# A change to a kernel

A Trainium2 kernel in raw Bass. Each change is traced through the code before it is run; then its result is given, and at the end why.

## The inputs

From the reference program:

~~~python
D_MODEL = 2048
BATCH = 1
SEQ = 256
DEPTH = 2
GRID_W = 64
HEAD_DIM = 128
A_HEADS = 8
A_KV_HEADS = 2
B_HEADS = 4
B_Q_LORA = 512
B_KV_LORA = 256
B_NOPE = 128
B_ROPE = 64
B_V = 128
C_HEADS = 4
WIN_ROWS = 8
WIN_COLS = 16
D_MIX = A_HEADS * HEAD_DIM + B_HEADS * B_V + C_HEADS * HEAD_DIM
Q_BLOCK = 128
ROPE_THETA = 10000.0
NORM_EPS = 1e-6
IN_SPLITS = (
    A_HEADS * HEAD_DIM,
    A_KV_HEADS * HEAD_DIM,
    A_KV_HEADS * HEAD_DIM,
    A_HEADS * HEAD_DIM,
    B_Q_LORA,
    B_KV_LORA,
    B_ROPE,
    B_HEADS * B_V,
    C_HEADS * HEAD_DIM,
    C_HEADS * HEAD_DIM,
    C_HEADS * HEAD_DIM,
    C_HEADS * HEAD_DIM,
)
D_IN = sum(IN_SPLITS)
DEPTH_2 = 1
MIX_WIDTH = D_MODEL
NSA_HEAD_DIM = 64
NSA_HEADS = (MIX_WIDTH // 2) // NSA_HEAD_DIM
NSA_KV_HEADS = max(1, NSA_HEADS // 4)
NSA_GROUP = NSA_HEADS // NSA_KV_HEADS
NSA_WIDTH = NSA_HEADS * NSA_HEAD_DIM
NSA_KV_WIDTH = NSA_KV_HEADS * NSA_HEAD_DIM
CMP_LEN = 32
CMP_STRIDE = 16
CMP_HIDDEN = 128
EPS = 1e-6
def setup_inputs(seed=0):
    out = dict(first_inputs(seed))
    for name, value in second_inputs(seed + 1).items():
        if name != "x":
            out[name + "_2"] = value
    return out
def setup_inputs(seed=0):
    import zlib
    import numpy as np
    out = dict(_drawn_inputs(seed))
    spreads = {}
    factors = {'b_q_norm': 2.673,
     'b_ada_2': 7.85,
     'g_norm_mix_2': 8.0,
     'g_norm_ffn_2': 26.553,
     'g_norm_final_2': 8.058,
     'cmp_pe_k_2': 8.0,
     'cmp_pe_v_2': 43.693,
     'cmp_k_w1_2': 3.299,
     'cmp_k_w2_2': 3.147,
     'g_nsa_out_2': 64.0,
     'g_ret_out_2': 8.0,
     'peer_u_2': 2.669}
    for name, (base, spread) in spreads.items():
        noise = np.random.default_rng([zlib.crc32(name.encode()), seed]).standard_normal(out[name].shape)
        drawn = base * np.exp(spread * noise) if base else spread * noise
        out[name] = __import__('jax').numpy.asarray(drawn.astype(out[name].dtype))
    for name, factor in factors.items():
        out[name] = (out[name] * factor).astype(out[name].dtype)
    return out
~~~

## The kernel

This version passes the check below. Parts that the changes do not touch are left out, as marked.

~~~python
from contextlib import ExitStack
import numpy as np
import concourse.bass as bass
from concourse import mybir
P = 128
F32 = mybir.dt.float32
F32R = mybir.dt.float32r
F16 = mybir.dt.float16
U32 = mybir.dt.uint32
ALU = mybir.AluOpType
ACT = mybir.ActivationFunctionType
AX = mybir.AxisListType.X
SEQ, DM = 256, 2048
T = SEQ // P
KD = DM // P
LAYERS = 2
# ... lines 17 to 24 left out
PEER_HEADS, KEYS, TOPK = 8, 128, 16
PAIRS = PEER_HEADS * TOPK
MODS = 6
R = 4
UNIT = 2048
# ... lines 30 to 37 left out
G_EXP = G_WQ + WQ_G
PARTS = 4
PART = KEYS // PARTS
PART_G = PART // R
EXPERT_ORDER = ("U0", "U1", "V0", "U2", "V1", "U3", "V2", "V3")
G_OF = {name: G_EXP + i * PART_G for i, name in enumerate(EXPERT_ORDER)}
HALVED = "V2"
PASS_G = PART_G // 2
# ... lines 46 to 64 left out
GATE_CHUNKS = 16
C_Q, C_K, FM_C = 16, 20, 24
V_S, V_W, V_R, TM2_W = 0, 256, 512, 1536
NQ, KC, VC, KS, KW, RQ, RK, RG, FM2_C = 0, 8, 10, 12, 14, 16, 24, 32, 40
# ... lines 69 to 104 left out
        self.eng, self.sem, self.base, self.n = eng, sem, 0, 0
# ... lines 106 to 120 left out
def block(nc, stream, ada, cond, small, const1, const2, decays, keys, nbr_bias, g_post, g_final, x, out):
    ctx = ExitStack()
    def sb(name, shape, dt=F32):
        return ctx.enter_context(nc.sbuf_tensor(name, shape, dt))
    def sem(name):
        return ctx.enter_context(nc.semaphore(name))
    with ctx:
        X = sb("X", [P, T, DM])
        ring = sb("ring", [P, R, UNIT])
# ... lines 130 to 152 left out
        hh, hl = hhl[:, :, 0, :], hhl[:, :, 1, :]
        wh, wl = sb("wh", [P, 2, UNIT], F32R), sb("wl", [P, 2, UNIT], F32R)
        act_e = [sb("act0", [P, PART, SEQ]), sb("act1", [P, PART, SEQ])]
        ps = ctx.enter_context(nc.psum_tensor("ps", [P, 8, 512], F32))
# ... lines 157 to 222 left out
        score = area(0, T, 16, KEYS, buf=flat[1])
# ... lines 224 to 234 left out
        route = area(1536, 3, T, PAIRS, buf=table)
# ... lines 236 to 257 left out
        w_ready = [sem(f"w_ready{s}") for s in range(R)]
        unit_done = sem("unit_done")
# ... lines 260 to 267 left out
        tm_free, fm_free = sem("tm_free"), sem("fm_free")
        half_done, shaped, act_passed = sem("half_done"), sem("shaped"), sem("act_passed")
# ... lines 270 to 289 left out
        n_pt, n_pv, n_out = sem("n_pt"), sem("n_pv"), sem("n_out")
        n_read, vown_done, ot2_done = sem("n_read"), sem("vown_done"), sem("ot2_done")
        rss_done, rrs_done, r_normed = sem("rss_done"), sem("rrs_done"), sem("r_normed")
        r_ready = sem("r_ready")
# ... lines 294 to 303 stand in the diff
        g2_full, g2_done = sem("g2_full"), sem("g2_done")
        y_used = sem("y_used")
        gfin_ready = sem("gfin_ready")
        frs_done, fss_done, out_done = sem("frs_done"), sem("fss_done"), sem("out_done")
        fin_ready = sem("fin_ready")
        TM_N = TM_G + WO_G
        N_TM2 = LAYERS * TM_N
        N_WO2 = N_TM2 + TM2_G
# ... lines 312 to 318 stand in the diff
            sp.dma_start(ring[:, 0, :], stream[0]).then_inc(w_ready[0], 16)
            sp.dma_start(SM[:, :], small).then_inc(loaded, 16)
            sp.dma_start(X[:, :, :], x.rearrange("b (t p) d -> p (b t) d", p=P)).then_inc(loaded, 16)
            sp.dma_start(crow, cond.rearrange("p (a b) -> p a b", a=2)).then_inc(cond_ready, 16)
            for s in range(1, R):
                sp.dma_start(ring[:, s, :], stream[s]).then_inc(w_ready[s], 16)
            with sp.Fori(1, GROUPS) as g:
                for s in range(R):
                    sp.wait_ge(lo_done, g * R + (s + 1 - R))
                    sp.dma_start(ring[:, s, :], stream[g * R + s]).then_inc(w_ready[s], 16)
            sp.wait_ge(unit_done, G_OF["V3"] * R)
# ... lines 330 to 335 left out
        def _(pe):
            mm = pe.matmul
            def unit(g, s):
                pe.wait_ge(w_ready[s], 16 * (g + 1))
            def settle():
                pe.sem_inc(pe_passed, 1)
            def keep_awake(n, bank):
                for _ in range(n):
                    mm(ps[:, bank, 0:P], ident, ident, start=True, stop=True)
            def split(g, c):
                pe.wait_ge(lo_done, g * R + (c + 1))
            def operand_part(use, part):
                pe.wait_ge(hl_done, use * 4 + (part + 1))
                settle()
            def norm_part(l, part):
                pe.wait_ge(nl_done, l * 8 + 2 * (part + 1))
                settle()
            def rows_group(g, n, pair, cols=512, use=None, layer=None, after_first=None, place=(0, 1, 2, 3)):
                pe.wait_ge(tm_free, n + 1)
                for s in range(R):
                    if use is not None:
                        operand_part(use, s)
                    if layer is not None:
                        norm_part(layer, s)
                    split(g, s)
                    for t in range(T):
                        tok = slice(t * P, (t + 1) * P)
                        for kk in range(4):
                            w, k = slice(kk * 512, kk * 512 + cols), 4 * place[s] + kk
                            first, end = s == 0 and kk == 0, s == R - 1 and kk == 3
                            o = ps[:, 2 * pair + t, 0:cols]
                            mm(o, hh[:, k, tok], wh[:, s % 2, w], start=first, stop=False)
                            mm(o, hh[:, k, tok], wl[:, s % 2, w], start=False, stop=False)
                            last = mm(o, hl[:, k, tok], wh[:, s % 2, w], start=False, stop=end)
# ... lines 370 to 379 stand in the diff
                    mm(ps[:, 4 + c, :], wh[:, c % 2, w], hhl[:, k, :, :].rearrange("p a b -> p (a b)"), start=(k == 0), stop=False,
# ... lines 381 to 396 stand in the diff
                    if b % 2 == 0:
                        pe.wait_ge(xn_done, i * 8 + (b + 2))
                    for kk in range(2):
# ... lines 400 to 405 left out
            with pe.Fori(0, LAYERS) as l:
# ... lines 407 to 409 left out
                for p, cols in ((0, 512), (1, TM_END)):
                    rows_group(l * LAYER_G + (TM_G - 2 + p), l * TM_N + (TM_G - 2 + p), p, cols)
                with pe.Fori(0, FM_G) as i:
                    for c in range(R):
                        up(l * LAYER_G + i + TM_G, c, l * FM_C + i * R + c)
                pe.wait_ge(qk_ready, 2 * (l + 1))
                pe.wait_ge(fm_free, (l + 1) * FM_C + R)
                for b in range(5):
                    for half in range(2):
# ... lines 419 to 458 left out
                last.then_inc(unit_done, 1)
# ... lines 460 to 464 left out
                last.then_inc(unit_done, 1)
# ... lines 466 to 476 left out
                last.then_inc(unit_done, 1)
# ... lines 478 to 485 left out
                last.then_inc(unit_done, 1)
# ... lines 487 to 542 left out
            pe.wait_ge(fm_free, N_WQ + 1)
            for w in range(2):
                pe.wait_ge(cin_done, w + 1)
                if w == 1:
                    pe.wait_ge(fm_free, N_WQ + R)
                for u in range(2):
# ... lines 549 to 552 left out
                    last.then_inc(unit_done, 1)
            pe.wait_ge(hid_done, 1)
            mm(ps[:, 5, 0:4 * NCMP], c2("w2k"), hid[:, 0:4 * NCMP], start=True, stop=True).then_inc(kc_full, 1)
# ... lines 556 to 567 left out
            def nscores(i):
                g, br = i // 2, i % 2
                for r in range(4):
                    c, half = nsa_chunk(4 * g + r)
# ... lines 572 to 664 left out
            def gate_row(j, bank):
                for k in range(KD):
                    last = mm(ps[:, bank + k // 4, (k % 4) * P:(k % 4 + 1) * P],
                              mod[:, j * KD + k:j * KD + k + 1].to_broadcast([P, P]), ident, start=True, stop=True)
                return last
            for i in range(WO_G):
                rows_group(G_WO2 + i, N_WO2 + i, i % 2, use=None if i else LAYERS + 1, after_first=None if i else retained_rows)
# ... lines 672 to 676 left out
            keep_awake(24, 0)
            prenorm(LAYERS + 1, 4)
            def batch(n, b, bank):
                pe.wait_ge(hot_done, n + 1)
                for j in range(BATCH):
                    at = (j % 4) * TOKEN_COLS
                    last = mm(ps[:, bank + j // 4, at:at + GATE_PARTS * PART], hot1[:, b, j, :],
                              hot2[:, b, :, j, :], start=True, stop=True)
                last.then_inc(g_full, 1)
            def up_quarter(q):
                g0, n0 = G_OF[f"U{q}"], N_U + q * PART
# ... lines 688 to 700 stand in the diff
                    tok = slice(t * P, (t + 1) * P)
                    passes = [(stage_h, wh), (stage_h, wl), (stage_l, wh)]
                    for j, (lhs, rhs) in enumerate(passes):
                        for d in range(4):
                            last = mm(ps[:, 4 * t + d, :], lhs[:, c % 2, tok], rhs[:, c % 2, d * 512:(d + 1) * 512],
                                      start=first and j == 0, stop=last_unit and j == 2, skip_group_check=True)
                last.then_inc(unit_done, 1)
            def down_quarter(q):
                pe.wait_ge(g_used, (q + 1) * PART)
                pe.wait_ge(fm_free, N_U + min(q + 2, PARTS) * PART + R)
                if q == PARTS - 1:
                    pe.wait_ge(y_used, 2 * PARTS)
                g0 = G_OF[f"V{q}"]
                for c in range(R):
                    down(g0, c, c == 0, False)
                with pe.Fori(g0 + 1, g0 + PART_G - 1) as g:
                    for c in range(R):
                        down(g, c, False, False)
                for c in range(R):
                    down(g0 + PART_G - 1, c, False, c == R - 1)
            def down_half_unit(g, c, p, first, last_unit):
# ... lines 722 to 731 left out
                last.then_inc(unit_done, 1)
            def down_halves(q):
                pe.wait_ge(g_used, (q + 1) * PART)
                pe.wait_ge(fm_free, N_U + PARTS * PART + R)
                for p in range(2):
                    g0, n0 = G_OF[HALVED] + p * PASS_G, (q + 1) * PART + p * PASS_G * R
                    if p:
                        pe.wait_ge(g_used, n0)
                        pe.wait_ge(y_used, 2 * q + 2)
                    def slots(i, first, end):
                        for c in range(R):
                            batch(i * R + (n0 + c), c % 2, 4 * (c % 2) + 2 * (1 - p))
                            down_half_unit(i + g0, c, p, first and c == 0, end and c == R - 1)
                    slots(0, True, False)
                    with pe.Fori(1, PASS_G - 1) as i:
                        slots(i, False, False)
                    slots(PASS_G - 1, False, True)
            for j in range(WQ_G * R):
                up(G_WQ + j // R, j % R, N_WQ + j, use=None if j else LAYERS + 2)
            pe.wait_ge(fm_free, N_U + R)
            pe.wait_ge(keys_ready, 16)
            for t in range(T):
# ... lines 754 to 765 stand in the diff
                    last = pe.transpose(ps[:, a, t * P:(t + 1) * P], route[:, a, t, :], ident)
            last.then_inc(rt_full, 1)
            up_quarter(1)
            down_quarter(0)
# ... lines 770 to 775 left out
        def _(act):
            def f(o, i, func, **kw):
                return nc.scalar.activation(o, i, func, **kw)
            def square_sums(i):
                act.wait_ge(x_done, T * i + 1)
                f(Xn[:, 0, :], X[:, 0, :], ACT.Square, accum_out=ss2[:, 0:1]).then_inc(sq_done, 1)
                for half in range(2):
                    act.wait_ge(x_half if half == 0 else x_done, i + 1 if half == 0 else T * i + 2)
                    cols = slice(half * (DM // 2), (half + 1) * (DM // 2))
                    f(Xn[:, 1, cols], X[:, 1, cols], ACT.Square, accum_out=xs[:, half:half + 1]).then_inc(sq_done, 1)
            def prenorm(i, use, scale, shift, first=0):
                for part in range(4):
# ... lines 788 to 793 left out
                    act.wait_ge(ht_act, KD * (use - LAYERS) // 4 + 2 * (part + 1))
                    act.wait_ge(ht_dve, KD * (use - LAYERS) // 4 + 2 * (part + 1))
                    f(hh[:, 4 * part:4 * part + 4, :], hT[:, 4 * part:4 * part + 4, :], ACT.Copy).then_inc(hh_done, 1)
            def quarters(src):
                return [src[:, 4 * part:4 * part + 4, :] for part in range(4)]
            def high_operand(parts):
                for part in range(4):
                    f(hh[:, 4 * part:4 * part + 4, :], parts[part], ACT.Copy).then_inc(hh_done, 1)
            def high(g, c, free=False, cols=512):
                act.wait_ge(w_ready[c], 16 * (g + 1))
# ... lines 804 to 809 stand in the diff
                for c in range(R):
                    next_high(g, c, free and c == 0, cols if c < R - 1 else after)
                rows_out(dst, g, col, pair, cols)
# ... lines 813 to 826 stand in the diff
            def shape(dst, n, chunk, func):
                act.wait_ge(fm_free, n + (R + 1))
                act.sem_inc(act_passed, 1)
                f(dst[:, chunk, :], dst[:, chunk, :], func).then_inc(shaped, 1)
            high(0, 0, True).then_inc(hi_done, 1)
# ... lines 832 to 834 left out
            with act.Fori(0, LAYERS) as l:
                square_sums(l)
                for b in range(8):
                    act.wait_ge(ht_full, l * 8 + (b + 1))
                    if b == 4:
                        next_high(l * LAYER_G, 0, True)
                    for k in (2 * b, 2 * b + 1):
                        ins = f(hh[:, k, :], ps[:, b, (k % 2) * SEQ:(k % 2 + 1) * SEQ], ACT.Copy, scale=gcol[:, k:k + 1])
                    ins.then_inc(nh_done, 1)
                for c in range(1, R):
                    next_high(l * LAYER_G, c)
# ... lines 846 to 859 left out
                for b in range(0, 5, 2):
                    act.wait_ge(tr_full, 8 * l + (b + 1))
                    f(qkT[:, 2 * b:2 * b + 2, :], ps[:, b, :], ACT.Copy).then_inc(tr_done, 1)
# ... lines 863 to 876 left out
                act.wait_ge(unit_done, gl * R + 1)
                f(qnT, ps[:, 4:6, :], ACT.Copy).then_inc(lat_done, 1)
                act.wait_ge(unit_done, gl * R + 3)
                f(knT, ps[:, 4:6, :], ACT.Copy).then_inc(lat_done, 1)
                act.wait_ge(unit_done, gl * R + 4)
                f(vB, ps[:, 6:8, :], ACT.Copy).then_inc(lat_done, 1)
                act.sem_inc(hi_done, R)
                gw0 = l * LAYER_G + (TM_G + FM_G + LAT_G)
                def high_heads(part):
                    at = 4 * PLACE[part]
                    f(hh[:, at:at + 4, :], OT[:, 4 * part:4 * part + 4, :], ACT.Copy).then_inc(hh_done, 1)
                for j in range(ROUNDS):
                    if j < ROUNDS - 2:
                        act.wait_ge(t_full, ROUNDS * l + (j + 1))
                        f(probT[j % 2], ps[:, 4:6, :], ACT.Copy).then_inc(pt_done, 1)
                        exps(j + 2)
                    if j == 2:
                        high(gw0, 0).then_inc(hi_done, 1)
# ... lines 895 to 902 left out
                f(probT[1], ps[:, 4:6, :], ACT.Copy).then_inc(pt_done, 1)
# ... lines 904 to 918 left out
                act.wait_ge(unit_done, g * R + R)
# ... lines 920 to 948 left out
            act.wait_ge(unit_done, G_CMP * R + 2)
            f(hid[:, 0:4 * NCMP], ps[:, 4, 0:4 * NCMP], ACT.Gelu_apprx_tanh).then_inc(hid_done, 1)
            act.wait_ge(unit_done, G_CMP * R + 4)
            f(hid_heads, ps[:, 7, 0:4 * NCMP].rearrange("p (q n) -> p q n", q=4).unsqueeze(2).to_broadcast([P, 4, 8, NCMP]),
              ACT.Gelu_apprx_tanh).then_inc(hid_done, 1)
            act.sem_inc(hi_done, R)
            act.wait_ge(cs_done, 1)
            f(cprob, cprob, ACT.Exp).then_inc(ce_done, 1)
# ... lines 957 to 974 left out
            for i in range(8):
                act.wait_ge(n_t, i + 1)
                f(nprobT_flat[:, 0:8 * P], ps[:, 4:6, :], ACT.Copy).then_inc(n_pt, 1)
# ... lines 978 to 994 left out
            def high_part(part, src):
                f(hh[:, 4 * part:4 * part + 4, :], src, ACT.Copy).then_inc(hh_done, 1)
            act.wait_ge(n_full, 8)
            high(G_WO2, 0).then_inc(hi_done, 1)
# ... lines 999 to 1015 left out
            for i in range(WO_G):
                for c in range(R):
                    if i or c > 1:
                        next_high(G_WO2 + i, c)
                    if i == 1 and c == 0:
                        act.wait_ge(g1_full, 1)
                        act.wait_ge(hl_done, (LAYERS + 2) * 4)
                        f(grow.rearrange("p (a b) -> p a b", a=4), ps[:, 4:8, :], ACT.Copy).then_inc(grow_done, 1)
# ... lines 1024 to 1036 left out
            def high_v(g, c, q):
                high(g, c)
                chunk = (g - G_OF[f"V{q}"]) * R + c
                f(stage_h[:, c % 2, :], act_e[q % 2][:, chunk, :], ACT.Copy).then_inc(hi_done, 1)
            def high_pair(g, c, chunk):
                high(g, c)
                f(pairs[c % 2][:, 0, :, :], act_e[0][:, bass.ds(chunk, 2), :], ACT.Copy).then_inc(hi_done, 1)
            def down_halves(q):
                for p in range(2):
                    g0 = G_OF[HALVED] + p * PASS_G
                    with act.Fori(0, PASS_G - 1) as i:
# ... lines 1048 to 1053 left out
                    else:
                        high(G_OF["V3"], 0)
                        act.wait_ge(g_used, PARTS * PART)
                        f(stage_h[:, 0, :], act_e[1][:, 0, :], ACT.Copy).then_inc(hi_done, 1)
                        act.wait_ge(x_done, T * (LAYERS + 5))
                    act.wait_ge(unit_done, (g0 + PASS_G) * R)
                    f(ysum2[:, 0, :], ps[:, 2 * p:2 * p + 2, :], ACT.Copy).then_inc(y_used, 1)
# ... lines 1061 to 1063 left out
            def up_quarter(q):
                g0, dst = G_OF[f"U{q}"], act_e[q % 2]
                if q > 1:
                    act.wait_ge(unit_done, g0 * R)
# ... lines 1068 to 1081 stand in the diff
                        if c:
                            half_out(dst, g0, c - 1, c - 1)
                        if c > 1:
                            shape(dst, n0 + c - 2, c - 2, ACT.Gelu_apprx_tanh)
                    with act.Fori(1, PART_G - 1) as i:
                        for c in range(R):
                            next_high(i + g0, c)
                            half_out(dst, i + (g0 + (c - 1) // R), (c - 1) % R, i * R + (c - 1))
                            shape(dst, i * R + (n0 + c - 2), i * R + (c - 2), ACT.Gelu_apprx_tanh)
                    for c in range(R - 1):
                        high(g, c + 1).then_inc(hi_done, 1)
                        half_out(dst, g + (c - 1) // R, (c - 1) % R, chunk + c - 1)
# ... lines 1094 to 1103 stand in the diff
                else:
                    high(g + 1, 0)
# ... lines 1106 to 1112 stand in the diff
                    half_out(dst, g, R - 1, PART - 1)
                    for j in (PART - 2, PART - 1):
                        shape(dst, n0 + j, j, ACT.Gelu_apprx_tanh)
            def down_quarter(q):
                g0 = G_OF[f"V{q}"]
                with act.Fori(g0, g0 + PART_G - 1) as g:
                    down_slots(g, q)
                g = g0 + PART_G - 1
                for c in range(R - 1):
                    high_v(g, c + 1, q)
                if q < PARTS - 2:
                    high(g + 1, 0).then_inc(hi_done, 1)
            for j in range(WQ_G * R):
                next_high(G_WQ + j // R, j % R)
                if j:
                    half_out(qP, G_WQ + (j - 1) // R, (j - 1) % R, j - 1)
            half_out(qP, G_WQ + WQ_G - 1, R - 1, WQ_G * R - 1)
            act.wait_ge(sc_full, 1)
            f(score[:, 0], ps[:, 0:4, :], ACT.Copy).then_inc(sc_done, 1)
            up_quarter(0)
            act.wait_ge(routed, T)
# ... lines 1134 to 1140 left out
            act.wait_ge(unit_done, GROUPS * R)
            f(ysum[1][:, 0, :], ps[:, 0:4, :], ACT.Copy).then_inc(y_used, 1)
# ... lines 1143 to 1146 left out
        def _(pool):
            steps = Steps(pool, pool_step)
            pl = nc.gpsimd
            def rsqrt(parts, mean, out_ap, signal):
# ... lines 1151 to 1154 left out
                pl.tensor_tensor(out_ap, mean, power[:, 0:mean.shape[-1]], ALU.pow).then_inc(signal, 1)
            def rstd_of(i, wait_sem, signal):
# ... lines 1157 to 1175 left out
            with pool.Fori(0, LAYERS) as l:
# ... lines 1177 to 1185 left out
                pool.wait_ge(unit_done, l * (LAYER_G * R) + (TM_G + FM_G) * R)
# ... lines 1187 to 1191 left out
                pl.tensor_tensor(nb8, nb8, c1("nbr")[:, None, :].to_broadcast([P, 8, SEQ]), ALU.add).then_inc(bias_masked, 1)
# ... lines 1193 to 1203 left out
            pl.memset(kcz, 0.0).then_inc(zeroed, 1)
            pl.memset(cmp_in[0], 0.0).then_inc(zeroed, 1)
# ... lines 1206 to 1208 left out
            pool.wait_ge(unit_done, G_CMP * R)
            pl.memset(cmp_in[1], 0.0).then_inc(zeroed, 1)
            pl.memset(kz, 0.0).then_inc(zeroed, 1)
            pool.wait_ge(unit_done, G_CMP * R + 2)
# ... lines 1213 to 1223 left out
                rsqrt([(sums, sums, HD)], sums, rw[:, 8 * i:8 * i + 8], rrs_done)
            modulation(A_WO2 // 2, ADA_WO2)
            pool.wait_ge(sq_done, 3 * (LAYERS + 1) + T * WO_G)
            pool.sem_inc(pool_passed, 1)
# ... lines 1228 to 1233 stand in the diff
        def _(dve):
            v = nc.vector
            st = Steps(dve, dve_step)
            tt, ts, stt = v.tensor_tensor, v.tensor_scalar, v.scalar_tensor_tensor
            def normed(i):
                dve.wait_ge(prs_done, i + 1)
                for block in range(4):
                    cols = slice(block * 512, (block + 1) * 512)
                    for t in range(T):
                        ts(Xn[:, t, cols], X[:, t, cols], rstd2[:, t:t + 1], None, ALU.mult).then_inc(xn_done, 1)
            def prenorm(i, use, scale, shift, first=0):
# ... lines 1245 to 1258 left out
                dve.wait_ge(hl_done, use * 4 + 4)
# ... lines 1260 to 1262 left out
            def low_part(src, use, part, at=None):
                at = part if at is None else at
                k = slice(4 * at, 4 * at + 4)
                dve.wait_ge(hh_done, use * 4 + (part + 1))
                tt(hl[:, k, :], src, hh[:, k, :].bitcast(F32), ALU.subtract).then_inc(hl_done, 1)
            def low_operand(parts, use):
                for part in range(4):
                    low_part(parts[part], use, part)
                dve.wait_ge(hl_done, use * 4 + 4)
                dve.sem_inc(dve_passed, 1)
            def low(g, c, cols=512):
                dve.wait_ge(hi_done, g * R + (c + 1))
                return tt(blocks(wl[:, c % 2, :], cols), blocks(ring[:, c, :], cols), blocks(wh[:, c % 2, :].bitcast(F32), cols),
                          ALU.subtract)
            def next_low(g, c, cols=512):
                low(g + (c + 1) // R, (c + 1) % R, cols).then_inc(lo_done, 1)
            def column_sum(dst, n, c, chunk):
                dve.wait_ge(half_done, n + 1)
                tt(dst[:, chunk, :], dst[:, chunk, :], ps[:, 4 + c, 0:SEQ], ALU.add).then_inc(fm_free, 1)
# ... lines 1282 to 1287 left out
            def take_modulation(part):
                first, end = MOD_CUTS[part], MOD_CUTS[part + 1]
                cols = slice(first, end)
                pair = mod_parts[:, 2 * first:2 * end].rearrange("p (a b) -> p a b", b=2)
                dve.wait_ge(a_used, 2 * end + 2)
                tt(mod[:, cols], pair[:, :, 0], pair[:, :, 1], ALU.add).then_inc(mod_sum, 1)
                dve.wait_ge(mod_sum, part + 1)
                tt(mod[:, cols], mod[:, cols], small_of("b_ada")[:, cols], ALU.add).then_inc(mod_done, 1)
            def rotate(dst, src, tmp, cos, sin, heads, half):
                def split(a):
                    return a.rearrange("p h (a s n) -> p h a s n", a=2, s=2)
# ... lines 1299 to 1308 left out
            low(0, 0).then_inc(lo_done, 1)
            dve.wait_ge(loaded, 32)
            dve.sem_inc(tm_free, 2)
            dve.sem_inc(fm_free, 4)
# ... lines 1313 to 1317 left out
            with dve.Fori(0, LAYERS) as l:
# ... lines 1319 to 1435 left out
                dve.wait_ge(unit_done, gl * R + 2)
# ... lines 1437 to 1449 left out
                dve.wait_ge(unit_done, gl * R + R)
                dve.sem_inc(lo_done, R)
                dve.wait_ge(shaped, (l + 1) * GATE_CHUNKS)
                g0 = l * LAYER_G + (TM_G + FM_G + LAT_G)
                for j in range(ROUNDS):
# ... lines 1455 to 1460 left out
                    if j == ROUNDS - 2:
                        low(g0, 0).then_inc(lo_done, 1)
# ... lines 1463 to 1490 left out
                dve.wait_ge(unit_done, (g0 + WO_G) * R)
# ... lines 1492 to 1498 left out
                for half in range(2):
                    w = slice(half * (DM // 2), (half + 1) * (DM // 2))
                    stt(X[:, 1, w], Y[:, 1, w], rstd2[:, 1:2], X[:, 1, w], ALU.mult, ALU.add).then_inc(x_done if half else x_half, 1)
# ... lines 1502 to 1506 left out
            def scales(a, j):
                stt(gsc[:, a, :], mod[:, j * KD:(j + 1) * KD], 1.0, g_pre[:, LAYERS + a, :], ALU.add, ALU.mult).then_inc(gsc_done, 1)
# ... lines 1509 to 1526 left out
            def blocks_of(w, half, gp):
                chunk, rows = (KC, VC)[w], slice(half * 64, half * 64 + 64)
# ... lines 1529 to 1533 left out
            def column_slots(i, begins=False, ends=False):
                for j in range(2 * R):
# ... lines 1536 to 1543 left out
                    if ends and j < 4:
                        if j == 0:
                            dve.wait_ge(zeroed, 2)
                            dve.wait_ge(c2_ready, 16)
                            dve.wait_ge(fm_free, N_FM + VC + R)
# ... lines 1549 to 1562 left out
            dve.wait_ge(fm_free, N_WQ + R)
# ... lines 1564 to 1584 left out
            for half in range(2):
                rows = slice(half * 64, half * 64 + 64)
                v.tensor_copy(kcz[rows, half * 2:half * 2 + 2, 0:NCMP],
                              ps[rows, 5, half * 2 * NCMP:(half * 2 + 2) * NCMP].rearrange("p (a b) -> p a b", a=2)).then_inc(kc_done, 1)
            dve.wait_ge(kc_full, 2)
            dve.wait_ge(unit_done, G_CMP * R + R)
            dve.sem_inc(lo_done, R)
# ... lines 1592 to 1608 left out
            tt(cprob, cprob, cmx.unsqueeze(2).to_broadcast([P, 32, NCMP]), ALU.subtract).then_inc(cs_done, 1)
# ... lines 1610 to 1658 left out
            def retained_chunks(i):
                for c in range(4 * i, 4 * i + 4):
                    dve.wait_ge(ot_full, 4 + c // 2 + 1)
                    stt(OT2[1][:, c, :], ps[:, 4 + c // 2, (c % 2) * SEQ:(c % 2 + 1) * SEQ], c2("g_ret")[:, c:c + 1],
                        PF2[:, RG + c, :], ALU.mult, ALU.mult).then_inc(ot2_done, 1)
# ... lines 1664 to 1701 left out
            low(G_WO2, 0).then_inc(lo_done, 1)
# ... lines 1703 to 1708 left out
            dve.wait_ge(shaped, LAYERS * GATE_CHUNKS + 8)
# ... lines 1710 to 1727 left out
            w = slice((WO_G - 1) * 512, DM)
            dve.wait_ge(unit_done, (G_WO2 + WO_G) * R)
# ... lines 1730 to 1737 left out
            prenorm(LAYERS + 1, LAYERS + 2, lambda k: gsc[:, 1, k:k + 1], lambda k: mod[:, 3 * KD + k:3 * KD + k + 1], 4)
            def low_v(g, c, q):
                low(g, c)
                chunk = (g - G_OF[f"V{q}"]) * R + c
                tt(stage_l[:, c % 2, :], act_e[q % 2][:, chunk, :], stage_h[:, c % 2, :].bitcast(F32),
                   ALU.subtract).then_inc(lo_done, 1)
            for j in range(WQ_G * R):
                next_low(G_WQ + j // R, j % R)
# ... lines 1746 to 1781 stand in the diff
            for t in range(T):
                top16([score[:, t, j, :] for j in range(16)], [half_v[:, j, :] for j in range(16)],
                      [half_i[:, j, :] for j in range(16)])
                st(v.tensor_copy(half_f, half_i))
# ... lines 1786 to 1798 left out
                for s, which in ((0, pick_fi), (1, pick_fj)):
                    shape = [P, PEER_HEADS * TOPK, TOPK]
                    m3 = match.rearrange("p h a b -> p (h a) b")
                    st(tt(m3, which.rearrange("p h k -> p (h k)").unsqueeze(2).to_broadcast(shape),
                          iota16[:, None, :].to_broadcast(shape), ALU.is_equal))
                    st.done()
# ... lines 1805 to 1816 stand in the diff
                st(v.tensor_reduce(hs[:, 0:8], gates, AX, ALU.add))
                st.done()
                st(v.reciprocal(hs[:, 8:16], hs[:, 0:8]))
# ... lines 1820 to 1825 stand in the diff
                return row.rearrange("p (n t) -> p n t", t=BATCH).unsqueeze(3).to_broadcast([P, SEQ // BATCH, BATCH, 2])
            def of_batches(row):
                return row.rearrange("p (n t) -> p n t", t=BATCH)
            st(ts(gate_at[:, :, 0, :, :], twice(ps[:, 2, 0:SEQ]), GATE_SCALE, None, ALU.mult))
            st(v.tensor_copy(index[:, :, :, :], ps[:, 0:2, 0:SEQ].unsqueeze(3).to_broadcast([P, 2, SEQ, 2])))
            st.done()
            st(stt(of_batches(gate_left), of_batches(ps[:, 2, 0:SEQ]), GATE_SCALE, gate_at[:, :, 0, :, 0], ALU.mult, ALU.subtract))
# ... lines 1833 to 1837 left out
            def halves(row):
# ... lines 1839 to 1842 left out
            def hot_first(t0, b):
                tt(halves(hot1[:, b, :, :]), pairs_of(index[:, 0, :, :], t0, KEYS), counts(0, KEYS), ALU.is_equal)
            def hot_second(q, n, t0, b):
                tt(halves(equal2[:, b, :, :]), pairs_of(index[:, 1, :, :], t0, PART), counts(q * PART, PART),
# ... lines 1847 to 1857 left out
            def gated(q, n, t0, b):
                dve.wait_ge(sum_step, n + 1)
                o = act_e[q % 2][:, :, bass.ds(t0, BATCH)]
# ... lines 1861 to 1870 left out
            def gate_slots(q, g, i, begins=False):
                dst = act_e[(q + 1) % 2]
                for c in range(R):
                    n, t0 = i * R + (q * PART + c), i * R * BATCH + c * BATCH
                    gate_ahead(q, n, t0, c)
# ... lines 1876 to 1882 stand in the diff
                tt(y[:, 1, :], ps[:, 4:8, :].rearrange("p a b -> p (a b)"), gate2row, ALU.mult).then_inc(y_used, 1)
            def add_sum(q):
                y = ysum[q % 2]
# ... lines 1886 to 1891 left out
            def low_pair(g, c, chunk):
                low(g, c)
                tt(pairs[c % 2][:, 1, :, :], act_e[0][:, bass.ds(chunk, 2), :], pairs[c % 2][:, 0, :, :].bitcast(F32),
                   ALU.subtract).then_inc(lo_done, 1)
            def take_half(p):
                dve.wait_ge(unit_done, (G_OF[HALVED] + (p + 1) * PASS_G) * R)
                tt(ysum2[:, 1, :], ps[:, 4 + 2 * p:6 + 2 * p, :].rearrange("p a b -> p (a b)"),
                   gate2row[:, p * (DM // 2):(p + 1) * (DM // 2)], ALU.mult).then_inc(y_used, 1)
            def add_half(p):
                cols = slice(p * (DM // 2), (p + 1) * (DM // 2))
                dve.wait_ge(y_used, 2 * (PARTS - 2) + 2 * (p + 1))
                st(tt(ysum2[:, 0, :], ysum2[:, 0, :], gate2row[:, cols], ALU.mult))
                st.done()
                for t in range(T):
                    tt(X[:, t, cols], X[:, t, cols], ysum2[:, t, :], ALU.add).then_inc(x_done, 1)
                dve.wait_ge(x_done, T * (LAYERS + 5 + p))
            def down_halves(q):
                for p in range(2):
                    g0, b0 = G_OF[HALVED] + p * PASS_G, p * PASS_G * R
                    n0, bank = (q + 1) * PART + b0, 2 * (1 - p)
                    if p:
                        take_half(0)
                    with dve.Fori(0, PASS_G - 1) as i:
                        for c in range(R):
                            gate_ahead(q + 1, i * R + (n0 + c), i * (R * BATCH) + (b0 + c) * BATCH, c)
                            gate_take(q + 1, i * R + (n0 + c), i * (R * BATCH) + (b0 + c) * BATCH, c, bank, 4)
# ... lines 1918 to 1921 left out
                    for c in range(R):
                        n, t0 = n0 + i * R + c, (b0 + i * R + c) * BATCH
# ... lines 1924 to 1930 left out
                        else:
# ... lines 1932 to 1934 left out
                            low_v(G_OF["V3"], 0, q + 1)
            def up_quarter(q):
                g0 = G_OF[f"U{q}"]
# ... lines 1938 to 1947 stand in the diff
                with dve.Fori(1, PART_G - 1) as i:
                    gate_slots(q - 1, i + g0, i)
                g, n, t0 = g0 + PART_G - 1, q * PART - R, SEQ - R * BATCH
                dst, chunk = act_e[q % 2], PART - R
                for c in range(R - 1):
# ... lines 1953 to 1959 stand in the diff
                if q == PARTS - 1:
                    low_pair(g + 1, 0, 0)
                    first_batch(q)
# ... lines 1963 to 1969 stand in the diff
                    for c in range(R):
                        low_v(g + (c + 1) // R, (c + 1) % R, q)
                for c in range(R - 1):
                    low_v(g0 + PART_G - 1, c + 1, q)
                if q < PARTS - 2:
                    first_batch(q + 1)
                    low(g0 + PART_G, 0).then_inc(lo_done, 1)
# ... lines 1977 to 1982 left out
            dve.wait_ge(shaped, SHAPED_U + PARTS * PART)
# ... lines 1984 to 1987 left out
            dve.wait_ge(unit_done, GROUPS * R)
# ... lines 1989 to 2061 left out
def rotary(n):
    half = n // 2
# ... lines 2064 to 2139 left out
~~~

## The check

Each version is built for the chip and then run in the instruction-level simulator with its race detector on. The run must end, and the outputs must be finite and agree with the reference within bounds. A version can fail by a data race, a semaphore race, a deadlock, NaN or inf, wrong values, a read of memory that it has not written, or a refusal by the build. The simulator fills memory that was never written with NaN and refuses most reads of bytes that still belong to an earlier tile. The race detector takes semaphore waits and drains, with what follows from them, as order. Queue order serves between TensorE's matmuls and transposes, except in the row-tile case below; on another engine it does not order a compute instruction's write after an earlier compute instruction's read, whatever the distance. It also counts as data races, when nothing orders them, two engines on one PSUM bank and 32-partition quadrant, reads included; two matmuls from different row tiles of one tiling mode into one bank and quadrant; and two Pool instructions in which different Q7 cores both read or both write the same 16 partitions, the cores being counted from each operand's start partition. A wait on an engine's compute instruction covers its earlier compute instructions. Most reads of SBUF or PSUM bytes last written under another tensor's name are refused, padding included.

## Change 1, to the kernel above

~~~diff
--- before.py
+++ after.py
@@ -294,10 +294,11 @@
         nss_done, nrs_done, n_normed, ot_full, ot_done = (sem("nss_done"), sem("nrs_done"), sem("n_normed"),
                                                           sem("ot_full"), sem("ot_done"))
         g1_full = sem("g1_full")
-        sc_full, sc_done, routed, rexp_in, rexp_done = sem("sc_full"), sem("sc_done"), sem("routed"), sem("rexp_in"), sem("rexp_done")
+        sc_full, sc_done, sc_done2, routed, rexp_in, rexp_done = sem("sc_full"), sem("sc_done"), sem("sc_done2"), sem("routed"), sem("rexp_in"), sem("rexp_done")
         rt_full = sem("rt_full")
         keys_ready = sem("keys_ready")
         hi_done, lo_done = sem("hi_done"), sem("lo_done")
+        hi_half, lo_half = sem("hi_half"), sem("lo_half")
         hh_done, hl_done = sem("hh_done"), sem("hl_done")
         nh_done, nl_done = sem("nh_done"), sem("nl_done")
         hot_step, sum_step, hot_done, g_full, g_used = sem("hot_step"), sem("sum_step"), sem("hot_done"), sem("g_full"), sem("g_used")
@@ -312,7 +313,7 @@
         N_FM = LAYERS * FM_G * R
         N_WQ = N_FM + FM2_G * R
         N_U = N_WQ + WQ_G * R
-        SHAPED_U = LAYERS * GATE_CHUNKS + (FM2_C - RG) - PART
+        SHAPED_U = LAYERS * GATE_CHUNKS + (FM2_C - RG)
         blk = ctx.enter_context(nc.Block())
         @blk.sync
         def _(sp):
@@ -370,10 +371,16 @@
                     last.then_inc(unit_done, 1)
                     if after_first is not None and s == 0:
                         after_first()
-            def up(g, c, n, use=None):
+            def up(g, c, n, use=None, halves=None):
                 pe.wait_ge(fm_free, n + 1)
-                split(g, c)
+                if halves is None:
+                    split(g, c)
+                else:
+                    pe.wait_ge(lo_half, halves)
                 for k in range(KD):
+                    if halves is not None and k == KD // 2:
+                        split(g, c)
+                        settle()
                     if use is not None and k % 4 == 0:
                         operand_part(use, k // 4)
                     w = slice(k * P, (k + 1) * P)
@@ -381,16 +388,6 @@
                        skip_group_check=True)
                     last = mm(ps[:, 4 + c, 0:SEQ], wl[:, c % 2, w], hh[:, k, :], start=False, stop=(k == KD - 1),
                               skip_group_check=True)
-                last.then_inc(unit_done, 1)
-            def up_narrow(g, c, n):
-                pe.wait_ge(fm_free, n + 1)
-                split(g, c)
-                o = ps[:, 4 + c, 0:SEQ]
-                for k in range(KD):
-                    w = slice(k * P, (k + 1) * P)
-                    mm(o, wh[:, c % 2, w], hh[:, k, :], start=(k == 0), stop=False)
-                    mm(o, wh[:, c % 2, w], hl[:, k, :], start=False, stop=False)
-                    last = mm(o, wl[:, c % 2, w], hh[:, k, :], start=False, stop=(k == KD - 1))
                 last.then_inc(unit_done, 1)
             def prenorm(i, first=0):
                 for b in range(8):
@@ -688,13 +685,16 @@
                 b0 = (q - 1) * PART
                 if q > 1:
                     pe.wait_ge(y_used, 2 * (q - 1))
-                with pe.Fori(0, PART_G) as i:
+                if q == 0:
+                    for c in range(R):
+                        up(g0, c, n0 + c, halves=c if c else None)
+                with pe.Fori(0 if q else 1, PART_G) as i:
                     for c in range(R):
                         if q:
                             batch(i * R + (b0 + c), c % 2, 2 * (c % 2))
                             up(i + g0, c, i * R + (n0 + c))
                         else:
-                            up_narrow(i + g0, c, i * R + (n0 + c))
+                            up(i + g0, c, i * R + (n0 + c), halves=i * R + c)
             def down(g, c, first, last_unit):
                 split(g, c)
                 for t in range(T):
@@ -754,12 +754,12 @@
                 for j in range(16):
                     last = mm(ps[:, 4 * t + j // 4, (j % 4) * P:(j % 4 + 1) * P], qP[:, j, t * P:(t + 1) * P],
                               keyT[:, j, :], start=True, stop=True)
-            last.then_inc(sc_full, 1)
-            pe.wait_ge(sc_done, 2)
+                last.then_inc(sc_full, 1)
+            pe.wait_ge(sc_done, 1)
             gate_row(5, 0).then_inc(g2_full, 1)
+            pe.wait_ge(sc_done2, 1)
             up_quarter(0)
             pe.wait_ge(g2_done, 1)
-            keep_awake(20, 0)
             pe.wait_ge(routed, T)
             for a in range(3):
                 for t in range(T):
@@ -804,6 +804,14 @@
                 if not free:
                     act.wait_ge(unit_done, g * R + (c - 1))
                 return f(blocks(wh[:, c % 2, :], cols), blocks(ring[:, c, :], cols), ACT.Copy)
+            def next_high_halves(g, c):
+                g, c = g + (c + 1) // R, (c + 1) % R
+                act.wait_ge(unit_done, g * R + (c - 1))
+                for half, signal in ((0, hi_half), (1, hi_done)):
+                    cols = slice(half * (UNIT // 2), (half + 1) * (UNIT // 2))
+                    if half == 0:
+                        act.wait_ge(w_ready[c], 16 * (g + 1))
+                    f(wh[:, c % 2, cols], ring[:, c, cols], ACT.Copy).then_inc(signal, 1)
             def next_high(g, c, free=False, cols=512):
                 high(g + (c + 1) // R, (c + 1) % R, free, cols).then_inc(hi_done, 1)
             def rows_slots(dst, g, col, pair, free=False, cols=512, after=512):
@@ -813,14 +821,6 @@
             def rows_out(dst, g, col, pair, cols=512):
                 act.wait_ge(unit_done, g * R + R)
                 f(dst[:, :, bass.ds(col, cols)], ps[:, 2 * pair:2 * pair + 2, 0:cols], ACT.Copy).then_inc(tm_free, 1)
-            def up_out(dst, g, c, chunk, func):
-                act.wait_ge(unit_done, g * R + (c + 1))
-                f(dst[:, chunk, :], ps[:, 4 + c, 0:SEQ], func).then_inc(fm_free, 1)
-            def up_slots(dst, g, chunk, func, follows=True):
-                for c in range(R):
-                    if follows or c < R - 1:
-                        next_high(g, c)
-                    up_out(dst, g, c, chunk + c, func)
             def half_out(dst, g, c, chunk):
                 act.wait_ge(unit_done, g * R + (c + 1))
                 f(dst[:, chunk, :], ps[:, 4 + c, SEQ:2 * SEQ], ACT.Copy).then_inc(half_done, 1)
@@ -1068,14 +1068,23 @@
                     f(ysum[q % 2][:, 0, :], ps[:, 0:4, :], ACT.Copy).then_inc(y_used, 1)
                 g, chunk, n0 = g0 + PART_G - 1, PART - R, N_U + q * PART
                 if q == 0:
-                    up_slots(dst, g0, 0, ACT.Gelu_apprx_tanh)
+                    def slots(g, j0, n, begins=False, ends=False):
+                        for c in range(R):
+                            if c < R - 1 or not ends:
+                                next_high_halves(g, c)
+                            if c or not begins:
+                                half_out(dst, g + (c - 1) // R, (c - 1) % R, j0 + (c - 1))
+                            if not begins:
+                                shape(dst, n + (c - 4), j0 + (c - 4), ACT.Gelu_apprx_tanh)
+                    slots(g0, 0, n0, begins=True)
                     act.wait_ge(g2_full, 1)
                     f(gate2row, ps[:, 0:4, :], ACT.Copy).then_inc(g2_done, 1)
                     with act.Fori(1, PART_G - 1) as i:
-                        up_slots(dst, i + g0, i * R, ACT.Gelu_apprx_tanh)
-                    for c in range(R - 1):
-                        high(g, c + 1).then_inc(hi_done, 1)
-                        up_out(dst, g, c, chunk + c, ACT.Gelu_apprx_tanh)
+                        slots(i + g0, i * R, i * R + n0)
+                    for t in range(T):
+                        act.wait_ge(rexp_in, t + 1)
+                        f(route[:, 2, t, :], route[:, 2, t, :], ACT.Exp).then_inc(rexp_done, 1)
+                    slots(g, chunk, n0 + chunk, ends=True)
                 else:
                     for c in range(R):
                         next_high(g0, c)
@@ -1094,10 +1103,6 @@
                         shape(dst, n0 + chunk + c - 2, chunk + c - 2, ACT.Gelu_apprx_tanh)
                 if q == 0:
                     high(g + 1, 0).then_inc(hi_done, 1)
-                    for t in range(T):
-                        act.wait_ge(rexp_in, t + 1)
-                        f(route[:, 2, t, :], route[:, 2, t, :], ACT.Exp).then_inc(rexp_done, 1)
-                    act.wait_ge(unit_done, g * R + R)
                 elif q == PARTS - 1:
                     act.wait_ge(g_used, q * PART)
                     high_pair(g + 1, 0, 0)
@@ -1106,7 +1111,9 @@
                     act.wait_ge(g_used, q * PART)
                     f(stage_h[:, 0, :], act_e[(q - 1) % 2][:, 0, :], ACT.Copy).then_inc(hi_done, 1)
                 if q == 0:
-                    up_out(dst, g, R - 1, chunk + R - 1, ACT.Gelu_apprx_tanh)
+                    half_out(dst, g, R - 1, PART - 1)
+                    for j in range(PART - R, PART):
+                        shape(dst, n0 + j, j, ACT.Gelu_apprx_tanh)
                 else:
                     half_out(dst, g, R - 2, PART - 2)
                     shape(dst, n0 + PART - 3, PART - 3, ACT.Gelu_apprx_tanh)
@@ -1228,6 +1235,17 @@
             group_squares(prs_done)
             pool.wait_ge(a_used, ADA_UNITS + 2)
             pool.dma_start(side, keys).then_inc(keys_ready, 16)
+            u0 = G_OF["U0"] * R
+            for j in range(1, PART):
+                c = j % R
+                for half in range(2):
+                    cols = slice(half * (UNIT // 2), (half + 1) * (UNIT // 2))
+                    if half:
+                        pool.wait_ge(hi_done, u0 + j + 1)
+                    else:
+                        pool.wait_ge(hi_half, j)
+                    pl.tensor_tensor(wl[:, c % 2, cols], ring[:, c, cols], wh[:, c % 2, cols].bitcast(F32),
+                                     ALU.subtract).then_inc(lo_done if half else lo_half, 1)
             pool.wait_ge(fss_done, T)
             rsqrt([(ms2, ss2, DM)], ms2, rstd2, frs_done)
         @blk.vector
@@ -1746,36 +1764,37 @@
                 if j:
                     column_sum(qP, N_WQ + j - 1, (j - 1) % R, j - 1)
             column_sum(qP, N_WQ + WQ_G * R - 1, R - 1, WQ_G * R - 1)
-            dve.wait_ge(sc_full, 1)
-            v.tensor_copy(score[:, 1].rearrange("p a b -> p (a b)"), ps[:, 4:8, :].rearrange("p a b -> p (a b)")).then_inc(sc_done, 1)
-            dve.wait_ge(sc_done, 2)
-            ahead_n = [0]
-            def ahead():
-                if ahead_n[0] < PART:
-                    ahead_n[0] += 1
-                    u = G_OF["U0"] * R + ahead_n[0]
-                    low(u // R, u % R).then_inc(lo_done, 1)
+            dve.wait_ge(sc_full, 2)
+            v.tensor_copy(score[:, 1].rearrange("p a b -> p (a b)"), ps[:, 4:8, :].rearrange("p a b -> p (a b)")).then_inc(sc_done2, 1)
+            dve.wait_ge(sc_done, 1)
+            dve.wait_ge(sc_done2, 1)
+            summed = [0]
+            def next_sum(lag=1):
+                summed[0] += 1
+                j = summed[0] - 1 - lag
+                if 0 <= j < PART:
+                    column_sum(act_e[0], N_U + j, j % R, j)
             def top16(rows, values, indices):
                 n = len(rows)
                 for j in range(n):
                     st(v.max(values[j][:, 0:8], rows[j]))
-                ahead()
+                next_sum()
                 st.done()
                 for j in range(n):
                     st(v.max_index(indices[j][:, 0:8], values[j][:, 0:8], rows[j]))
-                ahead()
+                next_sum()
                 st.done()
                 for j in range(n):
                     st(v.match_replace(rows[j], values[j][:, 0:8], rows[j], -3.0e38))
-                ahead()
+                next_sum()
                 st.done()
                 for j in range(n):
                     st(v.max(values[j][:, 8:16], rows[j]))
-                ahead()
+                next_sum()
                 st.done()
                 for j in range(n):
                     st(v.max_index(indices[j][:, 8:16], values[j][:, 8:16], rows[j]))
-                ahead()
+                next_sum()
                 st.done()
             iota16 = small_of("iota")[:, 0:TOPK]
             st(v.tensor_copy(iota_row[:, :], small_of("iota")))
@@ -1805,12 +1824,12 @@
                     st(tt(match, match, hf[:, :, s, :].unsqueeze(2).to_broadcast([P, PEER_HEADS, TOPK, TOPK]), ALU.mult))
                     st.done()
                     st(v.tensor_reduce(route[:, s, t, :], m3, AX, ALU.add))
-                    ahead()
+                    next_sum()
                     st.done()
                 gates = route[:, 2, t, :].rearrange("p (h k) -> p h k", h=PEER_HEADS)
                 tt(gates, top_v, top_v[:, :, 0:1].to_broadcast([P, PEER_HEADS, TOPK]), ALU.subtract).then_inc(rexp_in, 1)
-            while ahead_n[0] < PART:
-                ahead()
+            while summed[0] < PART - R - 3:
+                next_sum()
             for t in range(T):
                 gates = route[:, 2, t, :].rearrange("p (h k) -> p h k", h=PEER_HEADS)
                 dve.wait_ge(rexp_done, t + 1)
@@ -1820,6 +1839,9 @@
                 st.done()
                 tt(gates, gates, hs[:, 8:16].unsqueeze(2).to_broadcast([P, PEER_HEADS, TOPK]), ALU.mult).then_inc(routed, 1)
                 dve.wait_ge(routed, t + 1)
+            while summed[0] < PART + 1:
+                next_sum()
+            low(G_OF["U1"], 0).then_inc(lo_done, 1)
             dve.wait_ge(rt_full, 1)
             gate_at = gate_parts[:, :].rearrange("p (n g t two) -> p n g t two", g=GATE_PARTS, t=BATCH, two=2)
             def twice(row):
@@ -1876,7 +1898,7 @@
                     gate_take(q, n, t0, c)
                     low(g + (c + 1) // R, (c + 1) % R).then_inc(lo_done, 1)
                     if c or not begins:
-                        column_sum(dst, i * R + (N_U + q * PART + c - 1), (c - 1) % R, i * R + (c - 1))
+                        column_sum(dst, i * R + (N_U + (q + 1) * PART + c - 1), (c - 1) % R, i * R + (c - 1))
             def take_sum(q):
                 y = ysum[q % 2]
                 dve.wait_ge(g2_done, 1)
@@ -1938,10 +1960,7 @@
                 if q > 1:
                     dve.wait_ge(unit_done, g0 * R)
                     take_sum(q - 2)
-                if q == 1:
-                    dve.wait_ge(fm_free, N_U + PART + R)
-                else:
-                    dve.wait_ge(shaped, SHAPED_U + (q - 1) * PART)
+                dve.wait_ge(shaped, SHAPED_U + q * PART)
                 gate_slots(q - 1, g0, 0, True)
                 if q > 1:
                     add_sum(q - 2)
@@ -1953,7 +1972,7 @@
                     gate_ahead(q - 1, n + c, t0 + c * BATCH, c)
                     gate_take(q - 1, n + c, t0 + c * BATCH, c)
                     low(g, c + 1).then_inc(lo_done, 1)
-                    column_sum(dst, N_U + (q - 1) * PART + chunk + c - 1, (c - 1) % R, chunk + c - 1)
+                    column_sum(dst, N_U + q * PART + chunk + c - 1, (c - 1) % R, chunk + c - 1)
                 gate_sum(n + R - 1, 2 * ((R - 1) % 2), (R - 1) % 2)
                 gated(q - 1, n + R - 1, t0 + (R - 1) * BATCH, (R - 1) % 2)
                 dve.wait_ge(g_used, q * PART)
@@ -1963,7 +1982,7 @@
                 else:
                     low_v(g + 1, 0, q - 1)
                 for j in (PART - 2, PART - 1):
-                    column_sum(dst, N_U + (q - 1) * PART + j, j % R, j)
+                    column_sum(dst, N_U + q * PART + j, j % R, j)
             def down_quarter(q):
                 g0 = G_OF[f"V{q}"]
                 with dve.Fori(g0, g0 + PART_G - 1) as g:
~~~

### Trace

1. Hunks in order.
 - Semaphores `sc_done2`, `hi_half`, `lo_half` are added.
 - `SHAPED_U` loses its `- PART`.
 - PE `up` gains `halves`, and `up_narrow` goes.
 - PE `up_quarter(0)` peels its first group.
 - Scores signal `sc_full` once per t. `gate_row` waits `sc_done`, U0 waits `sc_done2`, and `keep_awake(20, 0)` goes.
 - ACT gains `next_high_halves`, loses `up_out`/`up_slots`, and U0 now uses `half_out` plus `shape`, with the `Exp` before the last group.
 - Pool computes `wl` for U0 units 1 to 31.
 - DVE replaces `ahead` with `next_sum` (column sums into `act_e[0]`), then does `low(G_OF["U1"], 0)`.
 - `column_sum` counts of the later quarters move by PART, and their `shaped` wait becomes `SHAPED_U + q * PART`.

2. Constants: PART = 32, PART_G = 8, R = 4, UNIT/2 = 1024. Let u0 = `G_OF["U0"]*R`; U0 units are j = 0..31, bank 4+(j%4), `wh`/`wl` slot j%2.

3. ACT high halves. `slots(g0, ..., begins=True)` makes units 1 to 4, the loop i = 1..6 makes 5 to 28, and the `ends` call makes 29, 30, 31: 31 units, so `hi_half` = j marks unit j. Unit 0 comes from `next_high` of the last WQ unit and unit 32 from `high(g + 1, 0)`. `hi_done` therefore stays u0+j+1 after unit j. Pool's `range(1, PART)` with `wait_ge(hi_half, j)` and `wait_ge(hi_done, u0 + j + 1)` matches.

4. Does PE read a half that is not written? k < 8 reads columns 0..1023 after `lo_half` >= j. That increment follows Pool's wait on `hi_half`, so both `wh` and `wl` half 0 are ready. At k = 8, `split` waits `lo_done` >= u0+j+1, whose Pool instruction waited `hi_done`. The first group passes halves None, 1, 2, 3, and i = 1 passes 4..7; the last is 31. Ready in each case.

5. Is slot reuse ordered? For unit j ACT waits `unit_done` >= u0+j-1, so unit j-2 is finished in PE. PE had waited for Pool's second half, which covers the first and Pool's reads of `wh`. Pool writes `wl[j%2]` only after `hi_half` j, which carries the same order. SP reloads `ring[:, c]` after `lo_done` of that unit, which is Pool's later read and follows ACT's `hi_done`. Pool's ring data arrived because ACT waited `w_ready`. No overlap remains.

6. `lo_done` now has two writers. Could Pool's increment for unit 1 land before DVE's for unit 0 and satisfy PE's u0+1? DVE issues the `next_low` that produces U0 unit 0, then the last WQ `column_sum`. PE waits `fm_free` >= N_U+R before the scores, and a wait on that sum covers the earlier low. Then come `sc_full` 1, ACT, `hi_half` 1, Pool. The increments are ordered. At the other end, DVE increments for unit 32 after `column_sum` 31, which follows `half_done`, unit 31 in PE and PE's wait on Pool's last increment. Ordered too, and with it the `wl[0]` write: `hi_done` of unit 32 implies unit 30 done.

7. Scores. t = 0 fills banks 0-3 and t = 1 banks 4-7. ACT reads 0-3 after `sc_full` 1 while PE writes 4-7; DVE reads 4-7 after `sc_full` 2. `gate_row(5, 0)` writes 0-3 after `sc_done` 1, and U0 writes 4-7 after `sc_done2` 1. The Trainium skill's PSUM page makes a bank and quadrant shared by two engines at once an error; no such pair occurs. DVE waits both signals before reading `score`. The transposes into banks 0-2 still wait `g2_done`, and the removed `keep_awake` provided no result.

8. PSUM in U0. `up` puts wh·[hh|hl] over 512 columns with `start` at k = 0, then adds wl·hh to columns 0..255. By the same page `start` clears the bank's bits and the rest accumulates. Columns 256..511 are copied by `half_out`; DVE adds columns 0..255 only after `half_done` n+1. ACT and DVE therefore never share the bank. PE reuses it at `fm_free` >= n+1, meaning column sum n-4 is done. The sum equals the three products of `up_narrow`.

9. Counts. `fm_free` starts at 4 and `shape` n waits n+5, so sum n is finished. `half_done` now grows by 32 in U0, so U1's first sum is N_U+32: `gate_slots(0, ...)` gives N_U + (0+1)*32 + c-1. The tail with q = 1 uses N_U+32+chunk+c-1. `shaped` base is LAYERS*GATE_CHUNKS+8, which matches the printed DVE wait of that value. Quarter q waits base + 32q, and the final wait is base + 128. All four quarters shape, so these are reachable and exact.

10. ACT shapes. Group 0: `half_out` 0,1,2, no shape. i = 1: half_out 3..6, shape 0..3. i = 6: half_out 23..26, shape 20..23. Last: half_out 27..30, shape 24..27. Then half_out 31 and shape 28..31. Each appears once, and the smallest dynamic index is 1*4-4 = 0.

11. Can the DVE routing and ACT lock? DVE's sum j needs `half_out` j, before which ACT has waited at most for shape j-4, that is sum j-4, already done. PE unit j also needs only sum j-4. ACT reaches the `Exp` after shape 23, so needs sum 23.
 `while summed[0] < PART - R - 3` runs to 25, whose last j is 23, after both `rexp_in` increments and before `rexp_done`. So ACT gets there.
 The opposite danger is DVE asking for sum 27 or later before `rexp_in` 2, since `half_out` 27 follows the Exp. That needs 29 calls. Printed calls are 5 + 2 per t; any second `top16` per t, in omitted lines, makes 24 in all. Sum 22 is then the latest. No cycle in that reading.

12. After the exps DVE calls until `summed` = 33, so j = 24..31. PE finishes U0 and then waits `routed` T, which DVE has issued before those sums. ACT's shape 24 waits sum 24, which DVE reaches after `rexp_done`. `low(G_OF["U1"], 0)` needs ACT's `high(g + 1, 0)`, which waits for its `w_ready` and unit 30 and stands behind shapes 24 to 27 on ACT, whose sums DVE issues before this `low`. `rt_full` follows. No wait points backwards.

13. Pool neighbours. Before the loop is the keys DMA, issued after `a_used`; after it is `fss_done`, a final stage. No one needs Pool in between. The operands are SBUF only and the partitions the same in each, so no cross-core or PSUM problem arises. The output is F32R as DVE's was. `wh` is bitcast to F32, and the subtract is elementwise.

14. `act_e[0]` was already written during routing by the old `up_out`, so the new sums touch no new bytes against DVE's routing scratch. DVE's read of `act_e[0]` in U1 waits `shaped`. `route[:, 2, t, :]` goes through `rexp_in` and `rexp_done` as before. Three more semaphores are added; the total cannot be formed from the printed lines.

15. Weighing: no fault was found. The riskiest new access is Pool's `wl` write with the shared `lo_done`. It is closed by PE's `fm_free` wait before the scores at the start, and by sum 31 at the end. The remaining doubt is the number of `top16` calls in omitted lines and the semaphore total. The forecast is a pass.

Verdict before the run: it passes the check (chance of passing: 87 in 100).

### Result

The version passed the check.

## Why change 1 passed

A near version deadlocked:

~~~text
DeadlockException: Deadlock detected!
simulate(): machine quiescent with 14 timeline(s) still parked — deadlock:
  Core 0: DVE waits for ACT, ACT waits for DVE.
  The program has branches, so an instruction said to be still to come may never run.
  Core 0: DVE is stuck at I-12614 (TensorReduce, kernel.py:1834): rexp_done (Sem206) is 0 and must be >= 1. ACT I-8336 (Activation, kernel.py:778) would add 1, but comes 28 instructions after I-8296, where ACT is stuck; 1 more instruction would add to it.
  Core 0: ACT is stuck at I-829
~~~

From that version to this one:

~~~diff
--- before.py
+++ after.py
@@ -1082,4 +1082,7 @@
                     with act.Fori(1, PART_G - 1) as i:
                         slots(i + g0, i * R, i * R + n0)
+                    for t in range(T):
+                        act.wait_ge(rexp_in, t + 1)
+                        f(route[:, 2, t, :], route[:, 2, t, :], ACT.Exp).then_inc(rexp_done, 1)
                     slots(g, chunk, n0 + chunk, ends=True)
                 else:
@@ -1101,7 +1104,4 @@
                 if q == 0:
                     high(g + 1, 0).then_inc(hi_done, 1)
-                    for t in range(T):
-                        act.wait_ge(rexp_in, t + 1)
-                        f(route[:, 2, t, :], route[:, 2, t, :], ACT.Exp).then_inc(rexp_done, 1)
                 elif q == PARTS - 1:
                     act.wait_ge(g_used, q * PART)
@@ -1829,4 +1829,6 @@
                 gates = route[:, 2, t, :].rearrange("p (h k) -> p h k", h=PEER_HEADS)
                 tt(gates, top_v, top_v[:, :, 0:1].to_broadcast([P, PEER_HEADS, TOPK]), ALU.subtract).then_inc(rexp_in, 1)
+            while summed[0] < PART - R - 3:
+                next_sum()
             for t in range(T):
                 gates = route[:, 2, t, :].rearrange("p (h k) -> p h k", h=PEER_HEADS)
~~~

The place most likely to lock is the routing stretch of U0, where DVE and ACT wait on each other. ACT's `shape` of chunk j waits for DVE's column sum j, while DVE waits on `rexp_done`, which ACT's `Exp` raises.

In this version the `Exp` stands after the loop i = 1..6, whose last shape is 23. DVE, after both `rexp_in` increments, runs `while summed[0] < PART - R - 3`. That reaches 25 calls and, with a lag of one, sum 23. ACT can therefore reach the `Exp` with only the sums that DVE issues before its wait on `rexp_done`.

The near version had the `Exp` after the last group, behind shape 27, and no such loop on DVE. Its message shows DVE at a TensorReduce with `rexp_done` at 0, the needed Activation 28 instructions past where ACT is stuck. The text breaks off before naming ACT's wait; it is likely `shape` waiting on `fm_free`.

By the printed counts each edit alone would fail (not run). With only the loop, shape 24 lacks its sum. With only the move, 24 calls give sum 22 and shape 23 lacks its sum, if a second `top16` per t stands in the omitted lines. The rule, in-order engines waiting on counts in a cycle, comes from the code and the message.

On a chip. No chip run of this version is shown, and a pass in the simulator leaves that open.

The trace in hindsight. The forecast was right. Step 11 decided it: it set ACT's last shape before the `Exp` (23) against the loop's last sum (23) and found the danger from the other side, sum 27, which needs 29 calls. Recounted, these agree: `summed` of 25 gives 23, 29 gives 27, and 33 in step 12 gives 31. Step 11's total of 24 calls rested on an assumed second `top16` in omitted lines, and step 14 left the semaphore total open. The result settles that the build accepts the semaphores and that no cycle arises in the simulator. Step 15 ranked Pool's `wl` write as the riskiest; the near version broke at the DVE and ACT pair that step 11 had closed.

To carry over. When work that one engine must finish is interleaved by call count into another engine's stream, compute the last count each side has reached before every cross wait. Check that the work queued ahead of the awaited instruction needs no later count.
